# A change to a kernel

A Trainium2 kernel in raw Bass. Each change is traced through the code before it is run; then its result is given, and at the end why.

## The inputs

From the reference program:

~~~python
D_MODEL = 1024
BATCH = 1
SEQ = 1024
DEPTH = 1
DEC_BATCH = 1
DEC_SEQ = 1024
PAST_LEN = 128
MIX_W = D_MODEL
POOL_W = MIX_W // 2
N_POOL = 4
POOL_GROUP = POOL_W // N_POOL
POOL_WINDOWS = (2, 4, 8, 16)
HEAD_DIM = 64
N_HEADS = (MIX_W - POOL_W) // HEAD_DIM
N_KV = 2
GROUP = N_HEADS // N_KV
Q_W = N_HEADS * HEAD_DIM
KV_W = N_KV * HEAD_DIM
IN_W = POOL_W + Q_W + 2 * KV_W
AX_DIM = HEAD_DIM // 2
ROPE_THETA = 10000.0
GRID_W = 64
Q_BLOCK = 128
D_FF = ((8 * D_MODEL // 3 + 255) // 256) * 256
PLE_DIM = 256
EPS = 1e-6
kernel_name = "hybrid_pool_gqa_axial_encoder"
_drawn_inputs = setup_inputs
def setup_inputs(seed: int = 0) -> dict:
    key = jax.random.key(seed)
    ks = jax.random.split(key, 24)
    f32 = jnp.float32
    def nrm(k, shape, scale):
        return jax.random.normal(k, shape, f32) * scale
    def gain(k, shape):
        return 1.0 + 0.05 * jax.random.normal(k, shape, f32)
    return {
        "x_prompt": nrm(ks[0], (BATCH, SEQ, D_MODEL), 1.0),
        "x_sample": nrm(ks[1], (DEC_BATCH, DEC_SEQ, D_MODEL), 1.0),
        "p_prompt": nrm(ks[2], (DEPTH, BATCH, SEQ, PLE_DIM), 1.0),
        "p_sample": nrm(ks[3], (DEPTH, DEC_BATCH, DEC_SEQ, PLE_DIM), 1.0),
        "ln_mix_pre": gain(ks[4], (DEPTH, D_MODEL)),
        "ln_mix_post": gain(ks[5], (DEPTH, D_MODEL)),
        "w_in": nrm(ks[6], (DEPTH, D_MODEL, IN_W), D_MODEL ** -0.5),
        "pool_w": nrm(ks[7], (DEPTH, N_POOL, POOL_GROUP, POOL_GROUP), POOL_GROUP ** -0.5),
        "pool_scale": gain(ks[8], (DEPTH, POOL_W)),
        "q_norm": gain(ks[9], (DEPTH, HEAD_DIM)),
        "k_norm": gain(ks[10], (DEPTH, HEAD_DIM)),
        "w_out": nrm(ks[11], (DEPTH, MIX_W, D_MODEL), MIX_W ** -0.5),
        "ln_ffn_pre": gain(ks[12], (DEPTH, D_MODEL)),
        "ln_ffn_post": gain(ks[13], (DEPTH, D_MODEL)),
        "w_gate": nrm(ks[14], (DEPTH, D_MODEL, D_FF), D_MODEL ** -0.5),
        "w_up": nrm(ks[15], (DEPTH, D_MODEL, D_FF), D_MODEL ** -0.5),
        "w_down": nrm(ks[16], (DEPTH, D_FF, D_MODEL), D_FF ** -0.5),
        "w_ple_proj": nrm(ks[17], (DEPTH, PLE_DIM, D_MODEL), PLE_DIM ** -0.5),
        "w_ple_gate": nrm(ks[18], (DEPTH, D_MODEL, D_MODEL), D_MODEL ** -0.5),
        "b_ple_gate": nrm(ks[19], (DEPTH, D_MODEL), 0.02),
    }
def setup_inputs(seed=0):
    import zlib
    import numpy as np
    out = dict(_drawn_inputs(seed))
    spreads = {}
    factors = {'q_norm': 8.0, 'k_norm': 8.0, 'b_ple_gate': 29.053}
    for name, (base, spread) in spreads.items():
        noise = np.random.default_rng([zlib.crc32(name.encode()), seed]).standard_normal(out[name].shape)
        drawn = base * np.exp(spread * noise) if base else spread * noise
        out[name] = __import__('jax').numpy.asarray(drawn.astype(out[name].dtype))
    for name, factor in factors.items():
        out[name] = (out[name] * factor).astype(out[name].dtype)
    return out
~~~

## The kernel

This version passes the check below. Parts that the changes do not touch are left out, as marked.

~~~python
import itertools
from collections import namedtuple
from contextlib import ExitStack
import numpy as np
import concourse.bass as bass
from concourse import mybir
F32 = mybir.dt.float32
F32R = mybir.dt.float32r
BF16 = mybir.dt.bfloat16
ALU = mybir.AluOpType
ACT = mybir.ActivationFunctionType
AX = mybir.AxisListType
P = 128
D = 1024
# ... lines 15 to 19 left out
NPOOL = 4
# ... lines 21 to 117 left out
def encoder_layer(nc, x, xt, p, ident_d, cos_d, sin_d, edge_d, g_mix_pre, g_mix_post, w_in, pool_w,
# ... lines 119 to 125 left out
    u_d = nc.dram_tensor("pool_turned", (P, NPOOL, SEQ), F32, kind="Internal").ap()
    q_d = nc.dram_tensor("query_rows", (NT, P, NH * HD), F32, kind="Internal").ap()
    wf_d = nc.dram_tensor("out_folded", (NPOOL, P, D), F32, kind="Internal").ap()
# ... lines 129 to 131 left out
    with top:
# ... lines 133 to 167 left out
        fold_out = sb(s_f, "fold_out", [P, D])
# ... lines 169 to 172 left out
        chan = sb(one, "chan", [P, NPOOL, SEQ + 2 * PAD])
        poolw = sb(one, "poolw", [P, 2, NPOOL, P], F32R)
        edge = sb(one, "edge", [P, NPOOL, 2, PAD])
        pscale = sb(one, "pscale", [P, NPOOL])
        negmax = sb(one, "negmax", [P, NSTEP])
        rowsum = sb(one, "rowsum", [P, NSTEP])
        used = NSEQ * NKV * 2 * SEQ + NSEQ * NT * NKV * 2 * HD + NT * NH * HD + NPOOL * (SEQ + 2 * PAD) \
            + 2 * NPOOL * P + NPOOL * 2 * PAD + NPOOL + 2 * NSTEP
# ... lines 181 to 196 left out
        ubuf = sb(s_a, "ubuf", [P, 2, NPOOL, P])
# ... lines 198 to 300 left out
        S = {n: sem(n) for n in (
# ... lines 302 to 305 left out
            "u_stored", "k_stack", "k_turned", "k_stored", "q_rope", "step_v", "step_g", "pw_raw",
# ... lines 307 to 318 left out
            "fold_in", "fold_hi", "fold_split", "fold_done", "fold_out", "fold_st",
            "pads_set", "u_st0", "u_st1", "q_st0", "q_st1")}
        later = {**{f"op_in{i}": (f"strip_in{i}", 32) for i in range(NP)}, "fhi_out0": ("strip_in7", 32),
# ... lines 322 to 328 left out
                 "fs_in2": ("gains_in", 32), "fs_in3": ("xa_in1", 32 * NT), "fs_in4": ("pw_raw", 32 + 16 * NPOOL),
                 "fs_in5": ("first_in", 32 + 16 * (NH // 2)),
                 "p_in": ("fold_st", 16 * NPOOL),
                 "fb_in": ("fold_in", 16 * NPOOL),
                 "pp_hi": ("fold_hi", NPOOL),
                 "pp_split": ("fold_split", NPOOL),
                 "proj_done": ("fold_done", NPOOL),
                 "sig_done": ("fold_out", NPOOL),
# ... lines 337 to 359 left out
            h = 2 * u.n + m
            return S[f"raw_w{h % 3}"], sum(16 * (2 if UNITS[v // 2].down else 4) for v in range(h % 3, h + 1, 3))
        def acc_at(u, block):
            return 4 * u.q + block
        def x2_half(s, k, e):
            if s and k >= 3:
                return x2_half(0, k - 3, e)
            if s:
                return (x2o_0, x2o_1, x2e)[k][:, e]
            return x2f[:, k, e] if k < 3 else (x2h, x2l)[e][:, k - 3]
        def fill_slot(q):
            slot = q % FILL_SLOTS
            return stg[:, slot] if slot < 3 else fhi[:, slot - 3].rearrange("p x n -> p (x n)").bitcast(F32)
        def strip_place(k):
            return strips[:, k]
        def out_place(k):
            if k < 6:
                return wraw[:, k // 2, k % 2 * D:(k % 2 + 1) * D]
            return ws[:, k - 6].rearrange("p x n -> p (x n)")
        def own_rows(hc):
            return slice(HD, P) if hc // 2 % 2 else slice(0, HD)
        def other_rows(hc):
            return slice(0, HD) if hc // 2 % 2 else slice(HD, P)
        def ctraw(n):
            return stg[:, n % 2] if n > 1 else wraw[:, 0, n * D:(n + 1) * D]
        block = top.enter_context(nc.Block())
        @block.sync
        def _(sp):
            def const(dst, src):
                sp.dma_start(dst, src).then_inc(consts_in, 16)
            def turned_in(n):
                sp.dma_start(xt_a[:, n % 2], xt[n]).then_inc(S[f"xa_in{n % 2}"], 16)
            def rows_in(n):
                sp.dma_start(xs_a[:], x[n]).then_inc(S["xs_in"], 16)
            def strip(k):
                sp.dma_start(strip_place(k), w_in[k * P:(k + 1) * P, :]).then_inc(S[f"strip_in{k}"], 16)
            def out_strip(k):
                rows = wf_d[k] if k < NPOOL else w_out[k * P:(k + 1) * P, :]
                sp.dma_start(out_place(k), rows).then_inc(S[f"strip_in{k}"], 16)
            turned_in(0)
            sp.dma_start(gin[:], g_mix_pre).then_inc(S["first_in"], 16)
            kv = slice(POOL_W + Q_W, IN_W)
            sp.dma_start(strips[:, 0, kv], w_in[0:P, kv]).then_inc(S["first_in"], 16)
            sp.dma_start(strips[:, 0, 0:POOL_W + Q_W], w_in[0:P, 0:POOL_W + Q_W]).then_inc(S["strip_in0"], 16)
            turned_in(1)
            for k in range(1, KT):
                strip(k)
            rows_in(0)
            sp.dma_start(qtok[:].rearrange("p h d -> p (h d)").rearrange("p (g n) -> p g n", g=NPOOL),
                         pool_w).then_inc(S["pw_raw"], 16)
            sp.dma_start(pscale[:], pool_scale).then_inc(S["pw_raw"], 16)
            const(ident[:], ident_d)
            const(rope_c[:], cos_d)
            const(rope_s[:], sin_d)
            const(edge[:], edge_d.partition_broadcast(P))
            const(gqk[:, 0, :], q_norm.partition_broadcast(P))
            const(gqk[:, 1, :], k_norm.partition_broadcast(P))
            const(gpost2[:], g_ffn_post)
            const(bgate[:], b_pgate)
            def second_out(n):
                t, b = n - NT, n % 2
                sp.wait_ge(S["u_stored"], n + 1)
                sp.dma_start(u_d[:, :, t * P:(t + 1) * P], ubuf[:, b]).then_inc(S[f"u_st{b}"], 16)
                sp.wait_ge(S["q_rope"], n + 1)
                sp.dma_start(q_d[t], qbuf[:, b].rearrange("p h d -> p (h d)")).then_inc(S[f"q_st{b}"], 16)
            def fold_in(g):
                sp.wait_ge(S["strip_split"], KT)
                sp.wait_ge(S["fold_split"], g)
                sp.dma_start(fold_raw[:], w_out[g * P:(g + 1) * P, :]).then_inc(S["fold_in"], 16)
            sp.wait_ge(S["x_sum"], 1)
            rows_in(1)
            for n in range(2, NSEQ * NT):
                sp.wait_ge(S["ht_split"], n - 1)
# ... lines 433 to 443 stand in the diff
                second_out(n)
            stage_end(sp)
            for b in range(2):
                sp.wait_ge(S[f"u_st{b}"], 16 * (NT // 2))
                sp.wait_ge(S[f"q_st{b}"], 16 * (NT // 2))
            sp.wait_ge(S["fold_st"], 16 * NPOOL)
            for k in range(6):
                out_strip(k)
            def scales_through(hc):
                sp.wait_ge(*at_least("scales_made", hc + 1))
                sp.dma_start(r_d[hc], recip[:, hc % 2]).then_inc(on("scales_out"), 16)
            def scales_in(hc):
                sp.wait_ge(*at_least("scales_out", 16 * (hc + 1)))
                sp.wait_ge(*at_least("o_scaled", hc))
                sp.dma_start(scales[own_rows(hc)], r_d[hc].rearrange("p t -> (p t)").partition_broadcast(HD))\
                    .then_inc(on("scales_in"), 16)
            def cross(hc):
                sp.wait_ge(S["o_out"], hc + 1)
                sp.wait_ge(S["o_added"], hc)
                sp.dma_start(crossed[own_rows(hc)], ot[other_rows(hc)]).then_inc(on("crossed_in"), 16)
            def attended_out(hc):
                h, half = divmod(hc, 2)
                sp.wait_ge(*at_least("o_scaled", hc + 1))
                sp.dma_start(c_d[h // NH, own_rows(hc), KG + h % NH // 2, half * 512:(half + 1) * 512],
                             atb[own_rows(hc), half]).then_inc(on(f"at_out{half}"), 16)
            def pooled_out(job):
                s, (k, half) = job // NH, divmod(job % NH, 2)
                sp.wait_ge(S["m_ready"], job + 1)
                sp.dma_start(c_d[s, :, k, half * 512:(half + 1) * 512], plb[:, half]).then_inc(on(f"pl_out{half}"), 16)
            def mixed_in(n):
                s, t = n // NT, TILES[n % NT]
                sp.dma_start(ctraw(n).rearrange("p (k n) -> p k n", n=P), c_d[s, :, :, t * P:(t + 1) * P])\
                    .then_inc(on(f"ct_in{n % 2}"), 16)
            def block_out(hc):
                scales_through(hc)
                scales_in(hc)
                cross(hc)
                if hc:
                    attended_out(hc - 1)
            for h in range(NSEQ * NH):
                if h:
                    block_out(2 * h - 1)
                if h % 2 and 3 <= h < NH + 3:
                    m = (h - 3) // 2
                    sp.wait_ge(S["qh_ready"], 2 * (h - 1))
                    sp.dma_start(heads[:, :, 2 * m:2 * m + 2, :].rearrange("p t h d -> p t (h d)"),
                                 q_d[:, :, 2 * m * HD:(2 * m + 2) * HD].rearrange("t p n -> p t n"))\
                        .then_inc(on("q_back"), 16)
                block_out(2 * h)
                if h % 2 and h < NH:
                    sp.wait_ge(S["m_ready"], h + 1)
                    sp.dma_start(chan[:, h // 2, PAD:PAD + SEQ], u_d[:, h // 2, :]).then_inc(on("chan_in"), 16)
                pooled_out(h)
                if h == NH + 4:
                    for half in range(2):
                        sp.wait_ge(*at_least(f"at_out{half}", 16 * NH))
                        sp.wait_ge(*at_least(f"pl_out{half}", 16 * NH // 2))
                    sp.wait_ge(S["strip_split"], KT + 2)
                    mixed_in(0)
                    mixed_in(1)
            for k in range(6, KT):
                out_strip(k)
            last = 2 * NSEQ * NH - 1
            scales_through(last)
            scales_in(last)
            cross(last)
            stage_end(sp)
            def residual_rows(n):
                sp.dma_start(xs_d[:, n % 2, :], x[n // NT * NT + TILES[n % NT]]).then_inc(S[f"xd_in{n % 2}"], 16)
            attended_out(last - 1)
            sp.dma_start(gpost[:], g_mix_post.partition_broadcast(P)).then_inc(S["gains_in"], 16)
            for half in range(2):
                sp.wait_ge(*at_least(f"pl_out{half}", 16 * NSEQ * NH // 2))
# ... lines 517 to 969 left out
                pool.wait_ge(S["h2_forms"], 4 * pair + 2)
                alone(pool)
                nc.gpsimd.tensor_tensor(made[:, 1], hi[:, KG:KT], made[:, 0], ALU.subtract).then_inc(S["h2_forms"], 1)
                pool.wait_ge(S["h2_forms"], 4 * pair + 3)
                alone(pool)
                nc.gpsimd.tensor_tensor(made[:, 3], lo[:, KG:KT], made[:, 1], ALU.subtract).then_inc(S["h2_forms"], 1)
            pool.wait_ge(S["gains_in"], 32)
            alone(pool)
            for half in range(2):
                pool.wait_ge(*at_least(f"at_out{half}", 16 * NSEQ * NH))
                alone(pool)
                pool.wait_ge(*at_least(f"pl_out{half}", 16 * NSEQ * NH // 2))
                alone(pool)
            for n in range(NSEQ * NT):
                pool.wait_ge(S["x1_out"], n + 1)
                pool.wait_ge(S["h2_out"], n)
                nc.gpsimd.tensor_tensor(xg[:], x1t[:], gffn[:].unsqueeze(2).to_broadcast([P, KT, P]), ALU.mult)\
                    .then_inc(S["h2_ready"], 1)
                if n >= 2 and n % 2 == 0:
                    forms_made(n // 2 - 1)
                if n == 9:
                    pool.wait_ge(S["strip_split"], 2 * KT)
                    alone(pool)
                    for which in range(3):
                        sums(UNITS[0], which)
            forms_made(NT - 1)
            pool.wait_ge(S["w_split"], 2)
            pool.wait_ge(S["op_split"], 5)
            sums(UNITS[0], 3)
            for u in UNITS:
                nxt = UNITS[u.n + 1] if u.n + 1 < NU else None
                for i in range(NP):
                    if i == 0 and u.n and not UNITS[u.n - 1].down:
                        forms_of(UNITS[u.n - 1], 3)
                    if i == 1 and u.n:
                        sums(u, 3)
                    if u.down and u.part and i in (2, 4, 5):
                        add_base(u, (2, 4, 5).index(i))
                    if nxt and i in (3, 4, 5):
                        sums(nxt, i - 3)
                    if not u.down and i == 6:
                        for which in range(3):
                            forms_of(u, which)
                    if not u.down and u.seq == 1 and 6 <= u.j <= 9 and i in (2, 5):
                        n = 2 * (u.j - 6) + (i == 5)
                        t, r = stg[:, (POST_X2 + 2 * n) % 3, :], stg[:, (POST_X2 + 2 * n + 1) % 3, :]
                        pool.wait_ge(S["x2_scaled"], n + 1)
                        pool.wait_ge(S[f"stg_in{(POST_X2 + 2 * n + 1) % 3}"], staged(POST_X2 + 2 * n + 1))
                        nc.gpsimd.tensor_tensor(t, t, r, ALU.add).then_inc(S["x2_sum"], 1)
            for n in range(KT):
                pool.wait_ge(S["x2_scaled"], KT + n + 1)
                pool.wait_ge(S[f"xb_in{n % 2}"], 16 * (n // 2 + 1))
                nc.gpsimd.tensor_tensor(fb[:, n], fb[:, n], xb[:, n % 2], ALU.add).then_inc(S["fx_done"], 1)
        @block.tensor
        def _(pe):
            def mm(out, lhs, rhs, start, stop):
                return nc.tensor.matmul(out, lhs, rhs, start=start, stop=stop)
            def turn(out, src):
                return nc.tensor.transpose(out, src, ident[:])
            KV, U, Q = (POOL_W + Q_W, 2 * KV_W), (0, POOL_W), (POOL_W, Q_W)
            BANKS = {KV: (4, 0), U: (2, 1), Q: (3, 7)}
            DONE = {KV: "kv_done", U: "u_done", Q: "q_done"}
            def strip_columns(n, k, part):
                at, width = part
                for m, (a, b) in enumerate(((0, 0), (0, 1), (1, 0))):
                    last = mm(ps[:, BANKS[part][n % 2], 0:width], ht[:, n % 2, a, k, :],
                              win[:, b, k, at:at + width], k == 0 and m == 0, k == KT - 1 and m == 2)
                if k == KT - 1:
                    last.then_inc(S[DONE[part]], 1)
            def columns(n, part):
                pe.wait_ge(S["ht_split"], n + 1)
                pe.wait_ge(S[{KV: "v_split", U: "u_out", Q: "q_out"}[part]], n - 1)
                for k in range(KT):
                    strip_columns(n, k, part)
# ... lines 1044 to 1051 stand in the diff
                pe.wait_ge(S["k_stack"], n + 1)
                pe.wait_ge(S["k_stored"], n)
                for k in range(4):
                    last = turn(ps[:, 6, k * P:(k + 1) * P],
                                kstack[:, k // 2, 2 * (k % 2):2 * (k % 2) + 2, :]
                                .rearrange("p a d -> p (a d)"))
# ... lines 1058 to 1065 stand in the diff
                                  m == 0, m == 2)
                last.then_inc(S["fold_done"], 1)
            for n, k in [(n, k) for k in range(KT - 2) for n in range(2)] \
                    + [(n, k) for n in range(2) for k in range(KT - 2, KT)]:
                pe.wait_ge(S["ht_split"], n + 1)
                if k == 0:
                    pe.wait_ge(S["early_lo"], 1)
                for part in (KV, U, Q):
                    if k or part is U:
                        pe.wait_ge(S["strip_split"], k + 1)
                    strip_columns(n, k, part)
            for n in range(2, NSEQ * NT - 1):
                columns(n, KV)
                columns(n, U)
                if n == 2:
                    pe.wait_ge(consts_in, 16 * NCONST)
                    turn_rows(0)
                else:
                    turn_rows(n - 1)
# ... lines 1085 to 1092 stand in the diff
            turn_rows(last_n - 1)
            columns(last_n, U)
            turn_rows(last_n)
            stage_end(pe)
            def misc(key):
                pe.wait_ge(S["misc_free"], MISC[key])
            def turn_q(h, half):
                misc(("q", h, half))
                pe.wait_ge(S["qh_ready"], h * 2 + half + 1)
                for t in range(4):
                    last = turn(ps[:, 7, t * P:(t + 1) * P], qh[:, half, t].rearrange("p a d -> p (a d)"))
                last.then_inc(S["misc_done"], 1)
            def scores(s):
                h, u = s // NT, s % NT
                if s >= 2:
                    pe.wait_ge(S["exp_done"], s - 1)
                if u % 4 == 0:
                    pe.wait_ge(S["misc_free"], MISC[("q", h, u // 4)] + 1)
                b = 2 * (s % 2)
                for a in range(2):
                    for c in range(2):
                        last = mm(ps[:, b + c, :], qs[:, h % 2, u * P:(u + 1) * P],
                                  keys[:, h // NH, h % NH // GROUP, a, c * 512:(c + 1) * 512], a == 0, a == 1)
                last.then_inc(S["score_done"], 1)
            def turn_p(s, half):
                pe.wait_ge(S["exp_done"], s + 1)
                if s >= 1:
                    pe.wait_ge(S["p_split"], 2 * (s - 1) + half + 1)
                for k in range(4):
                    kt = 4 * half + k
                    last = turn(ps[:, 4 + half, k * P:(k + 1) * P],
                                prob[:, s % 2, kt * P:(kt + 1) * P])
                last.then_inc(S["p_turned"], 1)
            def pv(hc, j):
                h, b = hc // 2, hc % 2
                pe.wait_ge(S["p_split"], 2 * (4 * hc + 3) + j // 2 + 1)
                if j == 0 and hc >= 1:
                    pe.wait_ge(S["o_out"], hc)
                for kt in (2 * j, 2 * j + 1):
                    for e in range(2):
                        last = mm(ps[:, 6, :],
                                  values[:, h // NH * NT + kt, h % NH // GROUP].rearrange("p a d -> p (a d)"),
                                  pt[:, b, e, kt, :], kt == 0 and e == 0, kt == KT - 1 and e == 1)
                if j == 3:
                    last.then_inc(S["pv_done"], 1)
            turn_q(0, 0)
            turn_q(0, 1)
            scores(0)
            scores(1)
            for s in range(NSTEP):
                h, u = s // NT, s % NT
                if s + 2 < NSTEP:
                    scores(s + 2)
                turn_p(s, 0)
                if s >= 4:
                    pv(s // 4 - 1, s % 4)
                turn_p(s, 1)
                if u in (1, 3) and h + 1 < NSEQ * NH:
                    turn_q(h + 1, u // 2)
            for j in range(4):
                pv(2 * NSEQ * NH - 1, j)
            stage_left(pe)
            def mix_strip(n, c, k):
                s = n % 2
                for m, (a, b) in enumerate(((0, 0), (0, 1), (1, 0))):
                    last = mm(ps[:, 1 + 2 * s + c, :], ct[s][:, a, k, :],
                              w_out_at(k, b)[:, c * 512:(c + 1) * 512],
                              k == 0 and m == 0, k == KT - 1 and m == 2)
                if k == KT - 1:
                    last.then_inc(S["mix_done"], 1)
                elif n == NSEQ * NT - 1 and c == 1 and k in WOUT_FREE:
                    last.then_inc(S["wout_free"], 1)
            def mix_half(n, c):
# ... lines 1166 to 1306 left out
        def _(act):
# ... lines 1308 to 1332 left out
                act.wait_ge(S["x_recip"], n + 1)
                copy(values[:, n, :, 0, :], ps[:, b, KV_W:2 * KV_W].rearrange("p (k d) -> p k d", k=NKV),
                     scale=token(n)).then_inc(S["v_hi"], 1)
                act.wait_ge(S["k_stack"], n)
                copy(ktok[:].rearrange("p k d -> p (k d)"), ps[:, b, 0:KV_W], scale=token(n))\
                    .then_inc(S["k_raw"], 1)
            def k_root(n):
                act.wait_ge(S["k_sums"], n + 1)
                root(small[:, 6:6 + NKV], small[:, 6:6 + NKV], HD).then_inc(S["k_root"], 1)
            def u_rows(n):
                act.wait_ge(S["u_done"], n + 1)
                act.wait_ge(S["u_turned"], n)
                copy(utok[:], ps[:, (2, 1)[n % 2], :], scale=token(n)).then_inc(S["u_out"], 1)
            def q_rows(n):
                act.wait_ge(S["q_done"], n + 1)
                act.wait_ge(S["x_recip"], n + 1)
                act.wait_ge(S["q_rope"], n)
                copy(qtok[:].rearrange("p h d -> p (h d)"), ps[:, (3, 7)[n % 2], :], scale=token(n))\
                    .then_inc(S["q_out"], 1)
            def q_root(n):
                act.wait_ge(S["q_sums"], n + 1)
                nc.scalar.activation(small[:, 6:6 + NH], small[:, 6:6 + NH], ACT.Sqrt,
                                     bias=eps[:, 1:2], scale=1.0).then_inc(S["q_root"], 1)
            def turned_rows(n):
                t, b = n % NT, n % 2
                if n == NT:
                    act.wait_ge(S["fold_st"], 16 * NPOOL)
                act.wait_ge(S["u_turned"], n + 1)
                out = chan[:, :, PAD + t * P:PAD + (t + 1) * P]
                if n >= NT:
                    act.wait_ge(S[f"u_st{b}"], 16 * (t // 2))
                    out = ubuf[:, b]
                copy(out, ps[:, 5, :].rearrange("p (g n) -> p g n", g=NPOOL)).then_inc(S["u_stored"], 1)
                act.wait_ge(S["k_turned"], n + 1)
                copy(keys[:, n // NT, :, :, t * P:(t + 1) * P].rearrange("p k a n -> p (k a) n"),
                     ps[:, 6, :].rearrange("p (g n) -> p g n", g=4)).then_inc(S["k_stored"], 1)
            def fold_hi(g):
                act.wait_ge(S["fold_in"], 16 * (g + 1))
                act.wait_ge(S["fold_done"], g)
                copy(fold_hl[:, 0], fold_raw[:]).then_inc(S["fold_hi"], 1)
            def fold_back(g):
                act.wait_ge(S["fold_done"], g + 1)
                act.wait_ge(S["fold_st"], 16 * g)
                copy(fold_out[:], pair(5)).then_inc(S["fold_out"], 1)
            act.wait_ge(S["eps_set"], 1)
            root(small[:, 14:15], eps[:, 0:1], 1)
            turned_hi(0)
            act.wait_ge(S["first_in"], 32)
            kv, rest = slice(POOL_W + Q_W, IN_W), slice(0, POOL_W + Q_W)
            copy(win[:, 0, 0, kv], strips[:, 0, kv], scale=gin[:, 0:1]).then_inc(S["early_hi"], 1)
            act.wait_ge(S["strip_in0"], 16)
            copy(win[:, 0, 0, rest], strips[:, 0, rest], scale=gin[:, 0:1]).then_inc(S["strip_hi"], 1)
            turned_hi(1)
            for k in range(1, KT):
                strip(k)
            act.wait_ge(S["pw_raw"], 32)
            raw = qtok[:].rearrange("p h d -> p (h d)")
            for g in range(NPOOL):
                last = copy(poolw[:, 0, g], raw[:, g * P:(g + 1) * P], scale=pscale[:, g:g + 1])
            last.then_inc(S["early_hi"], 1)
            square(0)
            act.wait_ge(consts_in, 16 * NCONST)
            act.wait_ge(S["pads_set"], 1)
            act.wait_ge(S["early_lo"], 2)
            turned_hi(2)
            for n in range(NSEQ * NT - 1):
                square(n + 1)
                kv_rows(n)
                k_root(n)
                u_rows(n)
                if n:
                    turned_rows(n - 1)
                q_rows(n)
# ... lines 1406 to 1415 stand in the diff
            kv_rows(n)
            k_root(n)
            turned_rows(n - 1)
            u_rows(n)
            turned_rows(n)
            stage_end(act)
            def exp(s):
                act.wait_ge(S["max_done"], s + 1)
                if s >= 2:
                    act.wait_ge(S["p_turned"], 2 * (s - 2) + 2)
                nc.scalar.activation(prob[:, s % 2, :], pair(2 * (s % 2)), ACT.Exp,
                                     bias=negmax[:, s:s + 1], scale=1.0,
                                     accum_out=rowsum[:, s:s + 1]).then_inc(S["exp_done"], 1)
            def misc_wait(key):
                act.wait_ge(S["misc_done"], MISC[key] + 1)
            def q_out(h, half):
                misc_wait(("q", h, half))
                if half == 0 and h >= 2:
                    act.wait_ge(S["score_done"], NT * (h - 1))
                copy(qs[:, h % 2, half * 512:(half + 1) * 512], ps[:, 7, :]).then_inc(S["misc_free"], 1)
            def o_out(hc):
                act.wait_ge(S["pv_done"], hc + 1)
                if hc >= 1:
                    act.wait_ge(*at_least("crossed_in", 16 * hc))
                    act.wait_ge(S["o_added"], hc)
                copy(ot[:], ps[:, 6, :]).then_inc(S["o_out"], 1)
            def out_strip(k):
                act.wait_ge(S[f"strip_in{k}"], 32)
                copy(w_out_at(k, 0), out_place(k)).then_inc(S["strip_hi"], 1)
            def concat_hi(n):
                act.wait_ge(*at_least(f"ct_in{n % 2}", 16 * (n // 2 + 1)))
                if n >= 2:
                    act.wait_ge(S["mix_done"], 2 * (n - 1))
                copy(ct[n % 2][:, 0].rearrange("p k n -> p (k n)"), ctraw(n)).then_inc(S["c_hi"], 1)
            q_out(0, 0)
            q_out(0, 1)
            exp(0)
            exp(1)
            for b in range(2):
                act.wait_ge(S[f"u_st{b}"], 16 * (NT // 2))
                act.wait_ge(S[f"q_st{b}"], 16 * (NT // 2))
            for s in range(NSTEP):
                h, u = s // NT, s % NT
                for half in range(2):
                    act.wait_ge(S["p_turned"], 2 * s + half + 1)
                    if half == 0 and u % 4 == 0 and s >= 8:
                        act.wait_ge(S["pv_done"], s // 4 - 1)
                    copy(pt[:, (s // 4) % 2, 0, 4 * half:4 * half + 4, (u % 4) * P:(u % 4 + 1) * P],
                         ps[:, 4 + half, :].rearrange("p (k n) -> p k n", k=4)).then_inc(S["p_hi"], 1)
                    if half == 0 and s % 4 == 3 and s >= 7:
                        o_out(s // 4 - 1)
                if s + 2 < NSTEP:
                    exp(s + 2)
                if u in (1, 3) and h + 1 < NSEQ * NH:
                    q_out(h + 1, u // 2)
                if u == 4 and NH + 2 <= h < NH + 4:
                    act.wait_ge(S["score_done"], NSTEP // 2)
                    out_strip(h - NH - 2)
            concat_hi(0)
            act.wait_ge(S["score_done"], NSTEP)
            out_strip(2)
            o_out(2 * NSEQ * NH - 1)
            stage_end(act)
            def post_a(n):
                act.wait_ge(S["mix_done"], 2 * (n + 1))
                nc.scalar.activation(junk_d[:], pair(1 + 2 * (n % 2)), ACT.Square,
                                     accum_out=small[:, 4:5]).then_inc(S["m_sum"], 1)
                act.wait_ge(S["m_sum"], n + 1)
                root(small[:, 4:5], small[:, 4:5], D).then_inc(S["m_root"], 1)
            def post_b(n):
                act.wait_ge(S["x1_ready"], n + 1)
                nc.scalar.activation(junk_d[:], x1[:], ACT.Square,
                                     accum_out=small[:, 5:6]).then_inc(S["x1_sum"], 1)
                act.wait_ge(S["x1_sum"], n + 1)
# ... lines 1490 to 1700 left out
        def _(dve):
# ... lines 1702 to 1716 left out
                dve.wait_ge(rooted, n + 1)
                go(V.reciprocal(r, r))
                go(V.tensor_tensor(src, src, r.unsqueeze(2).to_broadcast([P, h, HD]), ALU.mult))
                go(V.tensor_tensor(src, src, gqk[:, gain:gain + 1, :].to_broadcast([P, h, HD]), ALU.mult))
                two = lambda ap: ap.rearrange("p h (d e) -> p h d e", e=2)
                row = lambda tb: tb[:, t:t + 1, :].unsqueeze(3).to_broadcast([P, h, HD // 2, 2])
                V.tensor_tensor(two(a), two(src), row(rope_c), ALU.mult)
                go(V.tensor_tensor(two(b), two(src), row(rope_s), ALU.mult))
                V.tensor_tensor(two(out)[:, :, :, 0], two(a)[:, :, :, 0], two(b)[:, :, :, 1], ALU.subtract)
                return V.tensor_tensor(two(out)[:, :, :, 1], two(b)[:, :, :, 0], two(a)[:, :, :, 1], ALU.add)
            def norm(n):
                s = n % 2
                dve.wait_ge(S["x_root"], n + 1)
                V.reciprocal(small[:, 2 + s:3 + s], small[:, s:s + 1]).then_inc(S["x_recip"], 1)
            def turned_lo(n):
                s = n % 2
                dve.wait_ge(S["ht_hi"], n + 1)
                V.tensor_tensor(ht[:, s, 1], xt_a[:, s], f(ht[:, s, 0]), ALU.subtract).then_inc(S["ht_split"], 1)
            def strip(k):
                dve.wait_ge(S["strip_hi"], k + 1)
                V.scalar_tensor_tensor(out=win[:, 1, k, :], in0=strip_place(k),
                                       scalar=gin[:, k:k + 1], in1=f(win[:, 0, k, :]),
                                       op0=ALU.mult, op1=ALU.subtract).then_inc(S["strip_split"], 1)
            def v_lo(n):
                dve.wait_ge(S["k_raw"], n + 1)
                V.scalar_tensor_tensor(
                    out=values[:, n, :, 1, :], in0=ps[:, (4, 0)[n % 2], KV_W:2 * KV_W].rearrange("p (k d) -> p k d", k=NKV),
                    scalar=small[:, 2 + n % 2:3 + n % 2], in1=f(values[:, n, :, 0, :]),
                    op0=ALU.mult, op1=ALU.subtract).then_inc(S["v_split"], 1)
            def k_rows(n, ropes):
                dve.wait_ge(S["q_rope"], ropes)
                head_sums(ktok[:], NKV, S["k_sums"])
                go(head_norm_rope(ktok[:], NKV, 1, n % NT, ktok[:], S["k_root"], n))
                dve.wait_ge(S["k_turned"], n)
                wide = ktok[:].unsqueeze(2).to_broadcast([P, NKV, 2, HD])
                go(V.tensor_copy(kstack[:, :, 0:2, :].bitcast(F32R), wide))
                V.tensor_tensor(kstack[:, :, 2:4, :], wide, kstack[:, :, 0:2, :], ALU.subtract)\
                    .then_inc(S["k_stack"], 1)
            def q_sum(n):
                dve.wait_ge(S["q_out"], n + 1)
                head_sums(qtok[:], NH, S["q_sums"])
            def q_rows(n):
                t, b = n % NT, n % 2
                out = heads[:, t]
                if n >= NT:
                    dve.wait_ge(S[f"q_st{b}"], 16 * (t // 2))
                    out = qbuf[:, b]
                head_norm_rope(qtok[:], NH, 0, t, out, S["q_root"], n).then_inc(S["q_rope"], 1)
            turned_lo(0)
            for cols, made, split in ((slice(POOL_W + Q_W, IN_W), "early_hi", "early_lo"),
                                      (slice(0, POOL_W + Q_W), "strip_hi", "strip_split")):
                dve.wait_ge(S[made], 1)
                V.scalar_tensor_tensor(out=win[:, 1, 0, cols], in0=strips[:, 0, cols], scalar=gin[:, 0:1],
                                       in1=f(win[:, 0, 0, cols]), op0=ALU.mult, op1=ALU.subtract)\
                    .then_inc(S[split], 1)
            turned_lo(1)
            for k in range(1, KT):
                strip(k)
            dve.wait_ge(S["early_hi"], 2)
            raw = qtok[:].rearrange("p h d -> p (h d)")
            for g in range(NPOOL):
                last = V.scalar_tensor_tensor(out=poolw[:, 1, g], in0=raw[:, g * P:(g + 1) * P],
                                              scalar=pscale[:, g:g + 1], in1=f(poolw[:, 0, g]),
                                              op0=ALU.mult, op1=ALU.subtract)
            last.then_inc(S["early_lo"], 1)
            norm(0)
            dve.wait_ge(consts_in, 16 * NCONST)
            turned_lo(2)
            for n in range(NSEQ * NT - 1):
                v_lo(n)
                k_rows(n, n)
                norm(n + 1)
                q_sum(n)
# ... lines 1790 to 1797 stand in the diff
            q_sum(n)
            q_rows(n)
            v_lo(n)
            k_rows(n, n + 1)
            stage_end(dve)
            def row_max(s):
                dve.wait_ge(S["score_done"], s + 1)
                V.tensor_reduce(negmax[:, s:s + 1], pair(2 * (s % 2)), AX.X, ALU.max, negate=True)\
                    .then_inc(S["max_done"], 1)
            def row_scales(hc):
                dve.wait_ge(S["exp_done"], 4 * hc + 4)
                dve.wait_ge(*at_least("scales_out", 16 * max(hc - 1, 0)))
                V.reciprocal(recip[:, hc % 2], rowsum[:, 4 * hc:4 * hc + 4]).then_inc(on("scales_made"), 1)
            for half in range(2):
                rows = heads[:, 4 * half:4 * half + 4, 0, :]
                go(V.tensor_copy(qh[:, half, :, 0, :].bitcast(F32R), rows))
                V.tensor_tensor(qh[:, half, :, 1, :], rows, qh[:, half, :, 0, :], ALU.subtract)\
                    .then_inc(S["qh_ready"], 1)
            def out_strip(k):
                dve.wait_ge(S["strip_hi"], KT + k + 1)
                V.tensor_tensor(w_out_at(k, 1), out_place(k), f(w_out_at(k, 0)),
                                ALU.subtract).then_inc(S["strip_split"], 1)
            def concat_lo(n):
                dve.wait_ge(S["c_hi"], n + 1)
                V.tensor_tensor(ct[n % 2][:, 1].rearrange("p k n -> p (k n)"), ctraw(n),
                                f(ct[n % 2][:, 0]).rearrange("p k n -> p (k n)"), ALU.subtract)\
                    .then_inc(S["c_split"], 1)
            row_max(0)
            row_max(1)
            for s in range(NSTEP):
                h, u = s // NT, s % NT
                if s + 2 < NSTEP:
                    row_max(s + 2)
                for half in range(2):
                    dve.wait_ge(S["p_hi"], 2 * s + half + 1)
                    at = (slice(None), (s // 4) % 2, slice(None), slice(4 * half, 4 * half + 4),
                          slice((u % 4) * P, (u % 4 + 1) * P))
                    V.tensor_tensor(pt[at][:, 1], ps[:, 4 + half, :].rearrange("p (k n) -> p k n", k=4),
                                    f(pt[at][:, 0]), ALU.subtract).then_inc(S["p_split"], 1)
                if s % 4 == 0 and s >= 4:
                    row_scales(s // 4 - 1)
                if u == 5 and NH + 2 <= h < NH + 4:
                    out_strip(h - NH - 2)
            row_scales(2 * NSEQ * NH - 1)
            concat_lo(0)
            dve.wait_ge(S["qh_ready"], 2 * NSEQ * NH)
            out_strip(2)
            stage_end(dve)
            def post_a(n):
                dve.wait_ge(S["m_root"], n + 1)
                go(V.reciprocal(small[:, 6:7], small[:, 4:5]))
                if n == 0:
                    dve.wait_ge(S["gains_in"], 32)
                dve.wait_ge(S["x1_ready"], n)
                V.scalar_tensor_tensor(out=mixn[:], in0=pair(1 + 2 * (n % 2)), scalar=small[:, 6:7],
                                       in1=gpost[:], op0=ALU.mult, op1=ALU.mult)\
                    .then_inc(S["mix_read"], 1)
                dve.wait_ge(S[f"xd_in{n % 2}"], (n // 2 + 1) * 16)
                dve.wait_ge(S["x1_turned"], n)
                dve.wait_ge(S["x1_root"], n)
                dve.wait_ge(S["mix_read"], n + 1)
                V.tensor_tensor(x1[:], mixn[:], xs_d[:, n % 2, :], ALU.add).then_inc(S["x1_ready"], 1)
            def post_b(n):
                dve.wait_ge(S["x1_root"], n + 1)
                go(V.reciprocal(small[:, 7:8], small[:, 5:6]))
                dve.wait_ge(S["h2_turned"], n)
                V.tensor_copy(rows_r[:], small[:, 7:8].to_broadcast([P, P])).then_inc(S["x1_scale"], 1)
            def h2_out(n):
                dve.wait_ge(S["h2_ready"], n + 1)
                dve.wait_ge(S["h2_turned"], n + 1)
                b = n // 2 % 2
                dve.wait_ge(S[f"h2_st{b}"], 16 * NP * (n // 4))
                at = (h2a, h2b)[n % 2][:, b]
                V.tensor_tensor(at, xg[:], ps[:, 7:8, 0:P].to_broadcast([P, KT, P]), ALU.mult).then_inc(S["h2_out"], 1)
# ... lines 1872 to 2172 left out
def edge_table():
    out = np.ones((NPOOL, 2, PAD), np.float32)
# ... lines 2175 to 2207 left out
~~~

## The check

Each version is built for the chip and then run in the instruction-level simulator with its race detector on. The run must end, and the outputs must be finite and agree with the reference within bounds. A version can fail by a data race, a semaphore race, a deadlock, NaN or inf, wrong values, a read of memory that it has not written, or a refusal by the build. The simulator fills memory that was never written with NaN and refuses most reads of bytes that still belong to an earlier tile. The race detector takes semaphore waits and drains, with what follows from them, as order. Queue order serves between TensorE's matmuls and transposes, except in the row-tile case below; on another engine it does not order a compute instruction's write after an earlier compute instruction's read, whatever the distance. It also counts as data races, when nothing orders them, two engines on one PSUM bank and 32-partition quadrant, reads included; two matmuls from different row tiles of one tiling mode into one bank and quadrant; and two Pool instructions in which different Q7 cores both read or both write the same 16 partitions, the cores being counted from each operand's start partition. A wait on an engine's compute instruction covers its earlier compute instructions. Most reads of SBUF or PSUM bytes last written under another tensor's name are refused, padding included.

## Change 1, to the kernel above

~~~diff
--- before.py
+++ after.py
@@ -433,11 +433,11 @@
                 turned_in(n)
                 sp.wait_ge(S["x_sum"], n)
                 rows_in(n)
-                if 3 <= n < 3 + NPOOL:
-                    fold_in(n - 3)
-                if 5 <= n < 5 + NPOOL:
-                    sp.wait_ge(S["fold_out"], n - 4)
-                    sp.dma_start(wf_d[n - 5], fold_out[:]).then_inc(S["fold_st"], 16)
+                if 4 <= n < 4 + NPOOL:
+                    fold_in(n - 4)
+                if 6 <= n < 6 + NPOOL:
+                    sp.wait_ge(S["fold_out"], n - 5)
+                    sp.dma_start(wf_d[n - 6], fold_out[:]).then_inc(S["fold_st"], 16)
                 if n - 5 >= NT:
                     second_out(n - 5)
             for n in range(NSEQ * NT - 5, NSEQ * NT):
@@ -1044,8 +1044,8 @@
             def turn_rows(n):
                 pe.wait_ge(S["u_out"], n + 1)
                 pe.wait_ge(S["u_stored"], n)
-                if 3 <= n < 3 + NPOOL:
-                    pe.wait_ge(S["fold_out"], n - 2)
+                if 4 <= n < 4 + NPOOL:
+                    pe.wait_ge(S["fold_out"], n - 3)
                 for k in range(NPOOL):
                     last = turn(ps[:, 5, k * P:(k + 1) * P], utok[:, k * P:(k + 1) * P])
                 last.then_inc(S["u_turned"], 1)
@@ -1058,8 +1058,8 @@
                 last.then_inc(S["k_turned"], 1)
             def fold(g):
                 pe.wait_ge(S["fold_split"], g + 1)
-                pe.wait_ge(S["u_stored"], g + 3)
-                pe.wait_ge(S["k_stored"], g + 3)
+                pe.wait_ge(S["u_stored"], g + 4)
+                pe.wait_ge(S["k_stored"], g + 4)
                 for c in range(2):
                     for m, (a, b) in enumerate(((0, 0), (0, 1), (1, 0))):
                         last = mm(ps[:, 5 + c, :], poolw[:, a, g, :], fold_hl[:, b, c * 512:(c + 1) * 512],
@@ -1085,8 +1085,8 @@
                 columns(n, Q)
                 if n == 2:
                     turn_rows(1)
-                if 3 <= n < 3 + NPOOL:
-                    fold(n - 3)
+                if 4 <= n < 4 + NPOOL:
+                    fold(n - 4)
             last_n = NSEQ * NT - 1
             columns(last_n, Q)
             columns(last_n, KV)
@@ -1406,10 +1406,10 @@
                 if 0 < n < NSEQ * NT - 2:
                     turned_hi(n + 2)
                 q_root(n)
+                if 4 <= n < 4 + NPOOL:
+                    fold_back(n - 4)
                 if 3 <= n < 3 + NPOOL:
-                    fold_back(n - 3)
-                if 2 <= n < 2 + NPOOL:
-                    fold_hi(n - 2)
+                    fold_hi(n - 3)
             n = NSEQ * NT - 1
             q_rows(n)
             q_root(n)
@@ -1790,8 +1790,8 @@
                 if 0 < n < NSEQ * NT - 2:
                     turned_lo(n + 2)
                 q_rows(n)
-                if 2 <= n < 2 + NPOOL:
-                    dve.wait_ge(S["fold_hi"], n - 1)
+                if 3 <= n < 3 + NPOOL:
+                    dve.wait_ge(S["fold_hi"], n - 2)
                     V.tensor_tensor(fold_hl[:, 1], fold_raw[:], f(fold_hl[:, 0]), ALU.subtract)\
                         .then_inc(S["fold_split"], 1)
             n = NSEQ * NT - 1
~~~

### Trace

1. The hunks, in diff order.
 - SP loop: `fold_in` moves from n=3..6 to n=4..7 and the `wf_d` store from n=5..8 to n=6..9. Touches `fold_raw`, `fold_out`, `wf_d`, `fold_in`, `fold_st`.
 - PE `turn_rows`: the `fold_out` wait moves to n=4..7 with value n-3. Guards PSUM banks 5 and 6.
 - PE `fold`: the `u_stored` and `k_stored` waits rise to g+4.
 - PE loop: `fold(n - 4)` runs at n=4..7.
 - ACT loop: `fold_back(n - 4)` at n=4..7, `fold_hi(n - 3)` at n=3..6.
 - DVE loop: the low split runs at n=3..6, waiting `fold_hi` >= n-2.

2. Trip counts. `second_out(n-5)` under `n - 5 >= NT`, with buffers `b = n % 2` and `NT // 2` stores each, fits NT=8 (SEQ/P) and NSEQ=2, so there are 16 tiles. SP runs n=2..15, PE n=2..14, ACT and DVE n=0..14. All shifted ranges (up to 9, 7, 7, 6) lie inside. Each stage still runs four times: `fold_in` and `fold_st` end at 64; `fold_hi`, `fold_split`, `fold_done` and `fold_out` at 4. The reuse thresholds `("fold_st", 16 * NPOOL)`, `("fold_hi", NPOOL)` and the like still match.

3. SP, index by index. At n=4: `fold_in(0)`, `fold_split` >= 0. At n=6: `fold_in(2)`, `fold_split` >= 2, then `fold_out` >= 1 and store to `wf_d[0]`. At n=9: `fold_out` >= 4 and store to `wf_d[3]`. Store g waits for `fold_out` g+1, which is its own `fold_back(g)`. Indices agree.

4. Can fold 0 start without a cycle? ACT trip 3 ends with `fold_hi(0)`, waiting `fold_in` >= 16 from SP n=4. SP n=4 needs `ht_split` >= 3 (`turned_lo(2)`, before DVE's loop) and `x_sum` >= 4. ACT trip n starts with `square(n+1)`; taking one increment per square, as SP's own waits imply, `square(3)` of trip 2 supplies the fourth. DVE's trip 3 then waits `fold_hi` >= 1. Nothing earlier depends on it.

5. Middle trip, ACT n=5: `fold_back(1)`, then `fold_hi(2)`. `fold_back(1)` needs `fold_done` >= 2 from PE trip 5's `fold(1)`, and `fold_st` >= 16 from SP n=6.
 - `fold(1)` needs `fold_split` >= 2 (DVE trip 4), and `u_stored`, `k_stored` >= 5, from `turned_rows(4)` in the same ACT trip 5 but ahead of `fold_back`. PE gets there through `turn_rows(4)`, which needs `fold_out` >= 1, given in ACT trip 4, and `k_stack` >= 5 from DVE trip 4.
 - SP n=6 first needs `ht_split` >= 5 (DVE trip 2), `x_sum` >= 6 (ACT trip 4), then `fold_in(2)` with `fold_split` >= 2 (DVE trip 4), then `fold_out` >= 1 (ACT trip 4).
 All are earlier than the waiting point.

6. Does SP block loads that ACT needs before it reaches the waited increments? In ACT trip n, `turned_hi(n+2)` needs the load from SP n+2, behind SP n+1. That trip waits `fold_split` >= n-3 (DVE trip n-1) and `fold_out` >= n-4 (ACT trip n-1). For n=6: SP 7 waits `fold_split` >= 3 from DVE trip 5 and `fold_out` >= 2 from ACT trip 5. Both precede, and the DVE trip 5 split needs only `fold_hi` >= 3 from ACT trip 5. No cycle closes here.

7. Last fold. DVE trip 6 makes split 4; PE trip 7 runs `fold(3)` after `turn_rows(6)`, waiting `u_stored` >= 7; ACT trip 7 has `turned_rows(6)` and then `fold_back(3)`, waiting `fold_st` >= 48 from SP n=8. SP n=8 needs `ht_split` >= 7 and `x_sum` >= 8 (ACT trip 6), and `fold_out` >= 3 (ACT trip 6). It proceeds.

8. Is the deadline in `turned_rows(8)` too early now? That call sits in ACT trip 9 and waits `fold_st` >= 64, from SP n=9. SP n=9 needs `ht_split` >= 8 (`turned_lo(7)`, DVE trip 5), `x_sum` >= 9 (ACT trip 7) and `fold_out` >= 4 (ACT trip 7). Of SP, even `square(10)` at the head of trip 9 needs only n=10, reached once those waits pass, with its own `ht_split` >= 9 and `x_sum` >= 10. One trip of slack has gone, but the wait remains satisfiable.

9. PSUM banks 5 and 6. `fold(g)` writes `ps[:, 5 + c, :]` at PE trip g+4, after `turn_rows(g+3)`, whose contents ACT reads in `turned_rows(g+3)`. The new waits at g+4 cover exactly that read. The following `turn_rows(g+4)` waits `fold_out` >= g+1, so `pair(5)` has been read out. For g=3, `turn_rows(7)` waits 4 and is included in the range. Both the writer-before-reader and reader-before-writer sides hold. The Trainium skill's PSUM page demands a semaphore per bank and quadrant; these waits supply it. Each half starts with `m == 0`, in its own bank, so accumulation is untouched.

10. `fold_raw` and `fold_hl`. The load of g+1 waits `fold_split` >= g+1, and the DVE split itself waited for `fold_hi` g+1, so both readers are finished. `fold_hi(g)` waits `fold_done` >= g, so the matmuls have read `fold_hl`; DVE trip 3+g writes the low half after `fold_hi` >= g+1, which carries that order. At DVE n=3 the value is 1, at n=6 it is 4: exact.

11. `fold_out`. `fold_back(g)` waits `fold_st` >= 16g before overwriting. Store g starts only after `fold_out` g+1, so two stores are never in flight on `fold_st`; a partial count from two DMAs, the hazard named on the Trainium skill's DMA page, cannot arise. The same alternation covers `fold_in` loads.

12. Do later buffers meet the longer fold? The layout lines are left out. `ubuf` is first written by `turned_rows(8)`, after `fold_st` >= 64. `qbuf` is first written by DVE `q_rows(8)`, behind `q_root` of ACT trip 8, itself behind `fold_back(3)` in trip 7 and its `fold_done` >= 4 wait; so fold matmuls, `fold_hi` and splits are ordered before it. No 64 wait on `fold_st` stands ahead of `q_rows(8)`, but none did before either: the only 64 wait in ACT came in trip 9 in both. An overlap there, if left unordered, would already have raced in the checked version, which ran clean.

13. DRAM: `out_strip(0..5)` reads `wf_d` after `fold_st` >= 64, unchanged. Values, operands and space are unchanged.

14. Weighing: every index moved by one consistently across SP, PE, ACT and DVE. The riskiest new access is the last store at SP n=9 against ACT's trip 9 reuse, closed by `act.wait_ge(S["fold_st"], 16 * NPOOL)`, with no cycle through it. The forecast is that the version passes; the residual doubt is the unseen layout lines.

Verdict before the run: it passes the check (chance of passing: 93 in 100).

### Result

The version passed the check. It also gave the right result on a Trainium2 chip.

## Why change 1 passed

A near version deadlocked:

~~~text
DeadlockException: Deadlock detected!
simulate(): machine quiescent with 17 timeline(s) still parked — deadlock:
  core 0 I-101: parked on SemWait { wait: SyncWait { sync_type: semaphore, id: 244, ant_name: Some("fold_split"), wait_mode: sem_ge_imm, wait_value: Some(2), wait_reg: None }, receive_overhead_ns: 0 }
  core 0 I-16795: parked on SemWait { wait: SyncWait { sync_type: semaphore, id: 245, ant_name: Some("fold_done"), wait_mode: sem_ge_imm, wait_value: Some(1), wait_reg: None }, receive_overhead_ns: 8 }
[cut]
~~~

From that version to this one:

~~~diff
--- before.py
+++ after.py
@@ -434,6 +434,6 @@
                 sp.wait_ge(S["x_sum"], n)
                 rows_in(n)
-                if 3 <= n < 3 + NPOOL:
-                    fold_in(n - 3)
+                if 4 <= n < 4 + NPOOL:
+                    fold_in(n - 4)
                 if 6 <= n < 6 + NPOOL:
                     sp.wait_ge(S["fold_out"], n - 5)
@@ -1409,6 +1409,6 @@
                 if 4 <= n < 4 + NPOOL:
                     fold_back(n - 4)
-                if 2 <= n < 2 + NPOOL:
-                    fold_hi(n - 2)
+                if 3 <= n < 3 + NPOOL:
+                    fold_hi(n - 3)
             n = NSEQ * NT - 1
             q_rows(n)
@@ -1791,6 +1791,6 @@
                     turned_lo(n + 2)
                 q_rows(n)
-                if 2 <= n < 2 + NPOOL:
-                    dve.wait_ge(S["fold_hi"], n - 1)
+                if 3 <= n < 3 + NPOOL:
+                    dve.wait_ge(S["fold_hi"], n - 2)
                     V.tensor_tensor(fold_hl[:, 1], fold_raw[:], f(fold_hl[:, 0]), ALU.subtract)\
                         .then_inc(S["fold_split"], 1)
~~~

Rule, from the code: a trip may wait only on work that its own later lines need not release.

The fragile place is `fold_hi(g)`, which waits `act.wait_ge(S["fold_done"], g)`. `fold(0)` now waits `pe.wait_ge(S["u_stored"], g + 4)`, that is 4, and the fourth increment comes from `turned_rows(3)` in ACT trip 4.

The near version kept `fold_hi(n - 2)`, so `fold_hi(1)` stood in ACT trip 3 and waited `fold_done` >= 1 ahead of `turned_rows(3)`: a cycle. I-16795, parked on `fold_done` at 1, is likely that wait. I-101, parked on `fold_split` at 2, is likely SP's `fold_in(2)` at n=5, since the second split needs `fold_hi(1)`.

Here `fold_hi(n - 3)` puts `fold_hi(1)` in trip 4, after `turned_rows(3)` and `fold_back(0)`. The other two hunks go with it. The DVE split at trip 3 matches `fold_hi(0)`. With `fold_in` still one trip earlier, SP n=5 would wait for the second split, made in DVE trip 4, before issuing load 6, which `turned_hi(6)` likely needs ahead of `fold_hi(1)` in ACT trip 4 (not run; that body is left out). The original kernel had `fold` at g+3 with `fold_hi(n - 2)`, the same spacing.

The trace in hindsight. No conclusion is found false. One detail in step 13 is wrong: only `out_strip(0..3)` read `wf_d`, since `wf_d[k] if k < NPOOL` sends 4 and 5 to `w_out`. Step 5 decided it: in ACT trip 5 it orders `turned_rows(4)`, `fold_back(1)`, `fold_hi(2)` and shows the second `fold_done` reachable, which also meets `fold_hi(2)`'s wait. Step 6 closes the SP side: SP n=7 waits `fold_split` >= 3 from DVE trip 5, before ACT trip 6. Step 14 ranks the last store as riskiest, whereas the near run failed on `fold_hi` one trip early. Step 4 rests on the unseen `square` body, step 6 on that of `turned_hi`, and step 12 on the left-out layout. The result settles step 12's `fold_out` doubt for this version in the simulator, and the chip result was also right.

To carry over. When a pipelined stage shared by several in-order engines moves by one trip, check for every stage that waits on it that the wait's producer needs nothing placed later on the waiting engine, and move the stage where it does.
